# A change to a kernel

A Trainium2 kernel in Tile. Each change is traced through the code before it is run; then its result is given, and at the end why.

## The inputs

From the reference program:

~~~python
D_MODEL = 1024
BATCH = 1
SEQ = 256
DEPTH = 2
GRID_W = 64
CTX_LEN = 256
N_EVEN = (DEPTH + 1) // 2
N_ODD = DEPTH // 2
N_MOD = 9
NORM_EPS = 1e-6
MACARON = 0.5
FFN_HIDDEN = 256 * ((8 * D_MODEL // 3 + 255) // 256)
DA_HEADS = D_MODEL // 128
DA_HEAD_DIM = 64
DA_WIDTH = DA_HEADS * 2 * DA_HEAD_DIM
DA_SUBLN_EPS = 1e-5
Q_BLOCK = 128
ROPE_BASE = 10000.0
SSD_HEAD_DIM = 64
SSD_INNER = D_MODEL
SSD_HEADS = SSD_INNER // SSD_HEAD_DIM
SSD_GROUPS = 2
SSD_STATE = 128
SSD_CONV = 5
SSD_CHUNK = 128
SSD_CONV_DIM = SSD_INNER + 2 * SSD_GROUPS * SSD_STATE
SSD_NORM_EPS = 1e-5
SSD_DT_MIN = 0.001
SSD_DT_MAX = 0.1
EVEN_IN = 3 * DA_WIDTH + SSD_INNER + SSD_CONV_DIM + 2 * SSD_HEADS
EVEN_OUT = DA_WIDTH + SSD_INNER
TM_HEAD = 64
TM_HEADS = D_MODEL // TM_HEAD
TM_DECAY_LORA = 64
TM_AAA_LORA = 64
TM_MV_LORA = 32
TM_GATE_LORA = 160
TM_GN_EPS = 64e-5
kernel_name = 'hybrid_diffattn_ssd_rwkv7_macaron_dit'
_first_inputs = setup_inputs
_narrow_inputs = setup_inputs
~~~

The reference program's inputs, by name, type and shape:

~~~text
x: float32 [1, 256, 1024]
c: float32 [1, 1024]
ctx: float32 [1, 256, 1024]
c_ctx: float32 [1024]
ada_w: float32 [2, 1024, 9216]
ada_b: float32 [2, 9216]
norm_w: float32 [2, 6, 1024]
ffn_w_in: float32 [2, 2, 1024, 5632]
ffn_w_out: float32 [2, 2, 2816, 1024]
ev_w_in: float32 [1, 1024, 5664]
ev_w_out: float32 [1, 2048, 1024]
da_lambda: float32 [1, 4, 64]
da_subln: float32 [1, 128]
ssd_conv_w: float32 [1, 5, 1536]
ssd_conv_b: float32 [1, 1536]
ssd_dt_bias: float32 [1, 2, 16]
ssd_a_log: float32 [1, 2, 16]
ssd_d: float32 [1, 16]
ssd_norm: float32 [1, 1024]
tm_mu: float32 [1, 6, 1024]
tm_w_r: float32 [1, 1024, 1024]
tm_w_k: float32 [1, 1024, 1024]
tm_w_v: float32 [1, 1024, 1024]
tm_w_o: float32 [1, 1024, 1024]
tm_w0: float32 [1, 2, 1024]
tm_w1: float32 [1, 2, 1024, 64]
tm_w2: float32 [1, 2, 64, 1024]
tm_a0: float32 [1, 2, 1024]
tm_a1: float32 [1, 2, 1024, 64]
tm_a2: float32 [1, 2, 64, 1024]
tm_g1: float32 [1, 1024, 160]
tm_g2: float32 [1, 160, 1024]
tm_k_k: float32 [1, 1024]
tm_k_a: float32 [1, 1024]
tm_r_k: float32 [1, 1024]
tm_ln_w: float32 [1, 1024]
tm_ln_b: float32 [1, 1024]
tm_v0: float32 [0, 1024]
tm_v1: float32 [0, 1024, 32]
tm_v2: float32 [0, 32, 1024]
~~~

## The kernel

This version passes the check below. Parts that the changes do not touch are left out, as marked.

~~~python
from contextlib import ExitStack
import math
import numpy as np
import concourse.bass as bass
import concourse.tile as tile
from concourse import mybir
F32 = mybir.dt.float32
F32R = mybir.dt.float32r
AF = mybir.ActivationFunctionType
ALU = mybir.AluOpType
AX = mybir.AxisListType
PSUM = bass.MemoryType.PSUM
D = 1024
T = 512
NF = 2816
NMOD = 9
class Weights:
    def __init__(self, K, ahead_raw, ahead_split):
        self.K, self.items = K, []
        self.n_raw = self.n_split = self.n_used = 0
        self.raw, self.parts = {}, {}
        self.ahead_raw, self.ahead_split = ahead_raw, ahead_split
        self.limit = None
    def add(self, key, src, shape, pool=None):
        self.items.append((key, src, shape, pool))
    def _load(self):
        key, src, shape, pool = self.items[self.n_raw]
        t = self.K.raw.tile([128, shape[0], shape[1]], F32, tag="raw", name="raw")
        if isinstance(src, list):
            n = shape[1] // len(src)
            for j, a in enumerate(src):
# ... lines 32 to 34 left out
        self.raw[self.n_raw] = t
        self.n_raw += 1
    def _split(self):
        K, i = self.K, self.n_split
        key, src, shape, pool = self.items[i]
        raw = self.raw.pop(i)
        p, tag = (K.w, "w") if pool is None else (K.wx, "wx")
        hi = p.tile([128, shape[0], shape[1]], F32R, tag=tag, name="whi")
        lo = p.tile([128, shape[0], shape[1]], F32R, tag=tag, name="wlo")
        K.nc.scalar.copy(out=hi, in_=raw)
        K.nc.vector.tensor_tensor(out=lo, in0=raw, in1=hi.bitcast(F32), op=ALU.subtract)
        self.parts[i] = (hi, lo)
        self.n_split += 1
    def run_ahead(self, n_split=None):
        n = len(self.items) if self.limit is None else self.limit
        want = min(n, self.n_used + (self.ahead_split if n_split is None else n_split))
        while self.n_split < want:
            while self.n_raw <= self.n_split:
                self._load()
            self._split()
        while self.n_raw < min(n, self.n_split + self.ahead_raw):
            self._load()
    def get(self, key, ahead=None):
        assert self.items[self.n_used][0] == key, (self.items[self.n_used][0], key)
        i = self.n_used
        self.n_used += 1
        if self.n_split <= i:
            self.n_used = i
            self.run_ahead(1)
            self.n_used = i + 1
        self.run_ahead(ahead)
        return self.parts.pop(i)
class Kern:
    def __init__(self, ctx, tc, ins, out):
        self.ctx, self.tc, self.nc, self.ins, self.out = ctx, tc, tc.nc, ins, out
        nc = self.nc
        P = lambda name, bufs, **kw: ctx.enter_context(tc.tile_pool(name=name, bufs=bufs, **kw))
# ... lines 72 to 78 stand in the diff
        self.open_stream()
    def open_stream(self):
        from contextlib import ExitStack
        self.stream = ExitStack()
        P = lambda name, bufs: self.stream.enter_context(self.tc.tile_pool(name=name, bufs=bufs, side="right", reuse_waits="tile"))
        self.htp, self.raw, self.w = P("ht", 1), P("raw", 5), P("w", 8)
        self.hth = self.htp.tile([128, 8, T], F32R, name="hth")
        self.htl = self.htp.tile([128, 8, T], F32R, name="htl")
# ... lines 87 to 95 stand in the diff
        elif len(shape) == 3:
            v = v.rearrange("p (a b c) -> p a b c", a=shape[0], b=shape[1])
        return v
    def setup(self):
        nc, i = self.nc, self.ins
        self.ident = self.const.tile([128, 128], F32, name="ident")
        ones = self.const.tile([128, 128], F32, name="ones")
        self.ones = ones
        nc.gpsimd.memset(ones, 1.0)
        nc.gpsimd.affine_select(out=self.ident, in_=ones, pattern=[[-1, 128]], compare_op=ALU.is_equal,
                                fill=0.0, base=0, channel_multiplier=1)
        self.mhalf = self.const.tile([128, 16], F32, name="mhalf")
        nc.gpsimd.memset(self.mhalf, -0.5)
        rows = self.const.tile([16, 128], F32, name="crows")
        nc.sync.dma_start(out=rows[0:8, :], in_=i["c"].rearrange("b (k p) -> (b k) p", p=128))
        nc.sync.dma_start(out=rows[8:16, :], in_=i["c_ctx"].rearrange("(k p) -> k p", p=128))
        cs = self.const.tile([16, 128], F32, name="csilu")
# ... lines 113 to 121 stand in the diff
            nc.sync.dma_start(out=br[0:72, :], in_=i["ada_b"][l].rearrange("(m p) -> m p", p=128))
            nc.sync.dma_start(out=br[72:120, :], in_=i["norm_w"][l].rearrange("s (k p) -> (s k) p", p=128))
            pb = self.bank((120,))
            nc.tensor.transpose(pb, br[0:120, :], self.ident[0:120, 0:120])
            c = self.const.tile([128, 120], F32, name=f"cols{l}")
            nc.vector.tensor_copy(c, pb)
            self.bc.append(c[:, 0:72].rearrange("p (m k) -> p m k", m=9))
            self.nwc.append(c[:, 72:120].rearrange("p (s k) -> p s k", s=6))
    def load_x(self, tt):
        x = self.tmp.tile([128, D], F32, tag="xt", name="xt", bufs=2)
        if self.first:
            src = self.ins["ctx" if tt < 2 else "x"][0, (tt % 2) * 128:(tt % 2) * 128 + 128, :]
        else:
# ... lines 135 to 165 stand in the diff
            w = self.nwc[l][:, 2 * s, :].unsqueeze(2).to_broadcast([128, 8, 2])
            nc.vector.scalar_tensor_tensor(out=o, in0=o, scalar=1.0, in1=w, op0=ALU.add, op1=ALU.mult)
            self.g[l, s] = o
        else:
            w = self.nwc[l][:, 2 * s + 1, :].unsqueeze(2).to_broadcast([128, 8, 2])
# ... lines 171 to 177 stand in the diff
    def ada_gate(self, l, s):
        nc = self.nc
        o = self.gt[l, s]
        t = self.gate_pool.tile([128, 2, D], F32, tag="gate", name="gate", bufs=1)
        for r in range(2):
            for h in range(2):
                ps = self.bank((4, 128))
                for k in range(4):
                    nc.tensor.transpose(ps[:, k, :], o[:, 4 * h + k, r:r + 1].to_broadcast([128, 128]), self.ident)
                nc.scalar.copy(out=t[:, r, 512 * h:512 * h + 512], in_=ps.rearrange("p a b -> p (a b)"))
        self.gate[l, s] = t
    def rstd(self, src, eps, n, junk):
        nc = self.nc
        ss = self.small.tile([128, 1], F32, tag="ss", name="ss")
        nc.scalar.activation(out=junk, in_=src, func=AF.Square, accum_out=ss)
        ms = self.small.tile([128, 1], F32, tag="ms", name="ms")
        nc.gpsimd.tensor_scalar(out=ms, in0=ss, scalar1=1.0 / n, scalar2=eps, op0=ALU.mult, op1=ALU.add)
        r = self.small.tile([128, 1], F32, tag="rstd", name="rstd")
        nc.gpsimd.tensor_tensor(out=r, in0=ms, in1=self.mhalf[:, 0:1], op=ALU.pow)
        return r
    def pre(self, tt, l, s, x):
        nc, r = self.nc, (1 if tt < 2 else 0)
        xn = self.tmp.tile([128, D], F32, tag="xn", name="xn")
        rs = self.rstd(x, 1e-6, D, xn)
        nc.vector.tensor_scalar(out=xn, in0=x, scalar1=rs, scalar2=None, op0=ALU.mult)
        hf = self.tmp.tile([128, 8, 128], F32, tag="hf", name="hf")
        g, sh = self.g[l, s], self.sh[l, s]
        for h in range(2):
            ps = self.bank((4, 128))
            for k in range(4):
                nc.tensor.transpose(ps[:, k, :], xn[:, (4 * h + k) * 128:(4 * h + k + 1) * 128], self.ident)
            for k in range(4):
                kk = 4 * h + k
                nc.vector.tensor_scalar(out=hf[:, kk, :], in0=ps[:, k, :], scalar1=g[:, kk, r:r + 1],
                                        scalar2=sh[:, kk, r:r + 1], op0=ALU.mult, op1=ALU.add)
        c = slice(tt * 128, tt * 128 + 128)
        nc.scalar.copy(out=self.hth[:, :, c], in_=hf)
        nc.vector.tensor_tensor(out=self.htl[:, :, c], in0=hf, in1=self.hth[:, :, c].bitcast(F32), op=ALU.subtract)
    def post(self, tt, l, s, y, x, keep=True):
        nc, r = self.nc, (1 if tt < 2 else 0)
        xn = self.tmp.tile([128, D], F32, tag="xn", name="xn")
        rs = self.rstd(y, 1e-6, D, xn)
        nc.vector.scalar_tensor_tensor(out=y, in0=y, scalar=rs, in1=self.gate[l, s][:, r, :], op0=ALU.mult, op1=ALU.mult)
        nc.vector.tensor_tensor(out=x, in0=x, in1=y, op=ALU.add)
        if keep:
            nc.sync.dma_start(out=self.xres[tt * 128:tt * 128 + 128, :], in_=x)
    def mm3(self, out, wh, wl, xh, xl, start, stop):
        mm = self.nc.tensor.matmul
        mm(out, lhsT=wh, rhs=xh, start=start, stop=False)
# ... lines 227 to 233 stand in the diff
                for u in range(2):
                    for kh in range(2):
# ... lines 236 to 241 stand in the diff
                        self.W.add(("out", l, s, hf, k),
                                   wo[k * 128:k * 128 + 256, hf * 512:hf * 512 + 512].rearrange("(k p) c -> p k c", p=128), (2, 512))
            else:
                for j, k in enumerate(range(m0, m0 + n)):
                    self.W.add(("fin", l, s, k), wo[k * 128:k * 128 + 128, :].rearrange("p (a c) -> p a c", a=2), (2, 512),
                               pool="wx" if j < 2 else None)
    def ffn_in(self, l, s, m, c0, n, gh, gl):
        nc = self.nc
        sg = []
        for u in range(2):
            ws = [self.W.get(("in", l, s, m, u, kh)) for kh in range(2)]
            for q in range(2):
                ps = self.bank((n,))
                for k in range(8):
# ... lines 256 to 261 stand in the diff
                    sg.append(t)
                else:
                    t = sg[q]
                    nc.vector.tensor_tensor(out=t[:, 0:n], in0=t[:, 0:n], in1=ps, op=ALU.mult)
                    a = self.gp.tile([128, T], F32R, tag="g", name="gh")
                    b = self.gp.tile([128, T], F32R, tag="g", name="gl")
                    nc.scalar.copy(out=a[:, 0:n], in_=t[:, 0:n])
                    nc.vector.tensor_tensor(out=b[:, 0:n], in0=t[:, 0:n], in1=a[:, 0:n].bitcast(F32), op=ALU.subtract)
                    gh.append(a)
                    gl.append(b)
    def ffn(self, l, s, tts, epi):
        nc = self.nc
# ... lines 274 to 283 stand in the diff
                    for k in range(0, nk, 2):
                        wh, wl = self.W.get(("out", l, s, hf, m0 + k))
                        for q in range(2):
                            for t in range(len(tts)):
                                ts = slice(t * 128, t * 128 + 128)
                                self.mm3(acc[t], gh[k + q][:, ts], gl[k + q][:, ts], wh[:, q, :], wl[:, q, :],
                                         k + q == 0, k + q == nk - 1)
                    for t in range(len(tts)):
                        ya = self.ya[:, t, hf * 512:hf * 512 + 512]
                        if p == 0:
                            nc.scalar.copy(out=ya, in_=acc[t])
                        else:
                            nc.vector.tensor_tensor(out=ya, in0=ya, in1=acc[t], op=ALU.add)
            else:
                ws = [self.W.get(("fin", l, s, m0 + k), ahead=nk - 1 - k) for k in range(nk)]
                order = list(range(2, nk)) + [0, 1]
                prev = None
                for t, tt in enumerate(tts):
                    ts = slice(t * 128, t * 128 + 128)
                    x = self.load_x(tt)
                    acc = [self.bank() for _ in range(2)]
                    for ks in (order[:-2], order[-2:]):
                        for hf in range(2):
                            for k in ks:
                                self.mm3(acc[hf], gh[k][:, ts], gl[k][:, ts], ws[k][0][:, hf, :], ws[k][1][:, hf, :],
                                         k == order[0], k == order[-1])
                    if prev:
                        self.ffn_end(prev, epi)
                    prev = (t, tt, acc, x)
                self.W.run_ahead(2)
                self.ffn_end(prev, epi)
    def ffn_end(self, prev, epi):
        t, tt, acc, x = prev
        for hf in range(2):
            ya = self.ya[:, t, hf * 512:hf * 512 + 512]
            self.nc.vector.tensor_tensor(out=ya, in0=ya, in1=acc[hf], op=ALU.add)
        epi(tt, self.ya[:, t, :], x)
# ... lines 321 to 333 left out
def plan0(K):
    w, wo = K.ins["ev_w_in"][0], K.ins["ev_w_out"][0]
    add = K.W.add
# ... lines 337 to 352 left out
    for p, ks in enumerate(OUT0):
# ... lines 354 to 361 left out
def proj_fm(K, name, m, evac, n=T, c0=0):
    ws = [K.W.get((name, m, kh)) for kh in range(2)]
    for q in range(2):
        ps = K.bank((n,))
        for k in range(8):
            wh, wl = ws[k // 4]
# ... lines 368 to 370 left out
def mixer0(K, epi, dbg=None):
    tc, nc, ins = K.tc, K.nc, K.ins
    ctx = K.ctx_stack()
    with ctx:
# ... lines 375 to 377 left out
        scr_pool = pool("m0d", 1, space=bass.MemoryType.DRAM)
        xfm = [mp.tile([128, T], F32, name=f"xfm{q}") for q in range(8)]
        rq, rg = None, None
        vctx = K.ctx_stack()
        side = lambda s, name, bufs: tc.tile_pool(name=name, bufs=bufs, side=s, reuse_waits="tile")
        with side("right", "ssd", 1) as sp:
            with side("right", "ssdt", 1) as tp:
                st = ssd(K, c, sp, tp, scr_pool, xfm)
            with side("right", "ssdg", 1) as gp:
                for g in range(2):
                    ssd_group(K, c, gp, g, *st, xfm)
                vtm = vctx.enter_context(side("left", "m0v", 1)).tile([128, 4, D], F32, name="vtm")
# ... lines 390 to 393 left out
        op = ctx.enter_context(side("right", "m0o", 1))
        ofm = [op.tile([128, T], F32, name=f"ofm{h}") for h in range(8)]
        with side("left", "att", 2) as ap:
            rq = attention(K, c, op, ap, vtm, ofm)
        vctx.close()
        with side("left", "gt", 2) as gp:
            rg = ssd_gate(K, c, op, gp, xfm)
# ... lines 401 to 403 left out
        out0(K, c, mp, xfm, ofm, rq, rg, epi)
def consts0(K, mp):
    nc, ins = K.nc, K.ins
    c = {}
    for d, op_mult in enumerate((-1, 1)):
# ... lines 409 to 413 left out
    nc.sync.dma_start(out=rows[0:60, :], in_=ins["ssd_conv_w"][0].rearrange("k (m p) -> (k m) p", p=128))
    nc.sync.dma_start(out=rows[60:72, :], in_=ins["ssd_conv_b"][0].rearrange("(m p) -> m p", p=128))
    nc.sync.dma_start(out=rows[72:80, :], in_=ins["ssd_norm"][0].rearrange("(m p) -> m p", p=128))
    nc.sync.dma_start(out=rows[80:81, :], in_=ins["da_subln"])
    ps = K.bank((81,))
    nc.tensor.transpose(ps, rows[0:81, :], K.ident[0:81, 0:81])
# ... lines 420 to 429 left out
    nc.sync.dma_start(out=db, in_=ins["ssd_d"][0].partition_broadcast(128))
# ... lines 431 to 435 left out
    with nc.allow_non_contiguous_dma(reason="32 values"):
        nc.sync.dma_start(out=dtc[96:128, 0:1], in_=ins["ssd_dt_bias"][0].rearrange("d (h o) -> (d h) o", o=1))
        nc.sync.dma_start(out=dtc[96:128, 1:2], in_=ins["ssd_a_log"][0].rearrange("d (h o) -> (d h) o", o=1))
# ... lines 439 to 443 left out
    nc.sync.dma_start(out=lb, in_=ins["da_lambda"][0].partition_broadcast(128))
# ... lines 445 to 452 left out
    nc.vector.tensor_tensor(out=ls[:, 0:1], in0=ls[:, 3:4], in1=ls[:, 2:3], op=ALU.subtract)
# ... lines 454 to 456 left out
    nc.sync.dma_start(out=co, in_=ins["rope_cos"])
    nc.sync.dma_start(out=si, in_=ins["rope_sin"])
# ... lines 459 to 468 left out
def ssd(K, c, sp, tp, scr_pool, xfm):
    tc, nc, ins = K.tc, K.nc, K.ins
    (wh, wl) = K.W.get(("dt",))
    ps = K.bank()
# ... lines 473 to 475 left out
    u = tp.tile([128, 4, T], F32, name="dtw")
# ... lines 477 to 482 left out
    pt = K.bank((4, 2, 32))
    for t in range(4):
        for w in range(2):
            nc.tensor.transpose(pt[:, t, w, :], u[s, 2 + w, t * 128:t * 128 + 128], K.ident[s, s])
    dtm = sp.tile([128, 4, 2, 32], F32, name="dtm")
    nc.vector.tensor_copy(dtm, pt)
    pa = [K.bank((4, 16)) for _ in range(2)]
# ... lines 490 to 498 left out
    nc.vector.tensor_tensor(out=toend, in0=ptot, in1=acs, op=ALU.subtract)
# ... lines 500 to 502 left out
    rows = tp.tile([32, 2, T], F32, name="acsr")
# ... lines 504 to 508 left out
    scr = scr_pool.tile([32, T], F32, name="acscr")
    for d in range(2):
        nc.sync.dma_start(out=scr[d * 16:d * 16 + 16, :], in_=rows[d * 16:d * 16 + 16, d, :])
    bfm = [sp.tile([128, T], F32, name=f"bfm{g}") for g in range(2)]
    cfm = [sp.tile([128, T], F32, name=f"cfm{g}") for g in range(2)]
    btm = sp.tile([128, 2, 4, 128], F32, name="btm")
    xtm = [sp.tile([128, 4, 512], F32, name=f"xtm{g}") for g in range(2)]
    def to_tm(src, dst):
        pt = K.bank((4, 128))
        for t in range(4):
            nc.tensor.transpose(pt[:, t, :], src[:, t * 128:t * 128 + 128], K.ident)
        nc.scalar.copy(out=dst, in_=pt)
    def conv(m, ps):
# ... lines 522 to 524 left out
        nc.scalar.copy(out=xp[:, :, 2:258], in_=ps.rearrange("p (a b) -> p a b", a=2))
# ... lines 526 to 540 left out
def vproj(K, vtm, hf):
    nc = K.nc
    acc = [K.bank() for _ in range(4)]
    for k in range(0, 8, 2):
        wh, wl = K.W.get(("v", hf, k))
        for q in range(2):
            for t in range(4):
                ts = slice(t * 128, t * 128 + 128)
                K.mm3(acc[t], K.hth[:, k + q, ts], K.htl[:, k + q, ts], wh[:, q, :], wl[:, q, :], k + q == 0, k + q == 7)
    for t in range(4):
        nc.scalar.copy(out=vtm[:, t, hf * 512:hf * 512 + 512], in_=acc[t])
def ssd_group(K, c, sp, g, dtm, acs, toend, cdec, scr, bfm, cfm, btm, xtm, xfm):
# ... lines 553 to 555 left out
    for d, seq in ((0, (0, 1, 2, 3)), (1, (1, 0, 3, 2))):
        for n, t in enumerate(seq[:3]):
            cs = slice(d * 16 + g * 8, d * 16 + g * 8 + 8)
            xw = sp.tile([128, 8, 64], F32, tag="xw", name="xw", bufs=2)
            nc.vector.tensor_tensor(out=xw, in0=xtm[:, t, :].rearrange("p (h e) -> p h e", h=8),
                                    in1=toend[:, t, cs].unsqueeze(2).to_broadcast([128, 8, 64]), op=ALU.mult)
# ... lines 562 to 564 left out
            if n == 0:
                nc.scalar.copy(out=h, in_=ps)
            else:
                nc.vector.tensor_tensor(out=h, in0=hs[d, t], in1=cdec[:, t, cs].unsqueeze(2).to_broadcast([128, 8, 64]),
# ... lines 569 to 571 left out
    for t in range(4):
# ... lines 573 to 576 left out
        for d in range(2):
# ... lines 578 to 582 left out
            for h in range(8):
                col = d * 16 + g * 8 + h
                nc.vector.tensor_scalar(out=e[:, h, :], in0=ab[:, h, :], scalar1=acs[:, t, col:col + 1], scalar2=0.0,
                                        op0=ALU.subtract, op1=ALU.min)
# ... lines 587 to 591 left out
            mats.append(e)
            if (d, t) in [k for k in hs]:
# ... lines 594 to 596 left out
                offs.append((f, hs[d, t]))
        for q in range(4):
            py = K.bank((128,))
            terms = [(lambda h, e=e: (xtm[:, t, h * 64:h * 64 + 64], e[:, h, :])) for e in mats]
            terms += [(lambda h, f=f, s=s: (s[:, h, :], f[:, h, :])) for f, s in offs]
            for n, term in enumerate(terms):
                for hh in range(2):
                    l, r = term(2 * q + hh)
                    nc.tensor.matmul(py[64 * hh:64 * hh + 64, :], lhsT=l, rhs=r, start=(n == 0), stop=(n == len(terms) - 1))
            f = 4 * g + q
            nc.vector.scalar_tensor_tensor(out=xfm[f][:, ts], in0=xfm[f][:, ts], scalar=c["d"][:, f:f + 1], in1=py,
# ... lines 608 to 614 stand in the diff
            t = ap.tile([128, T], F32, tag=name, name=name, bufs=3)
            if name == "q":
                nc.scalar.activation(out=t, in_=ps, func=AF.Copy, scale=0.125)
            else:
                nc.scalar.copy(out=t, in_=ps)
            u = ap.tile([128, 256], F32, tag="rope", name="rope")
            nc.vector.stream_shuffle(u, t[:, 256:512], [(i + 16) % 32 for i in range(32)])
# ... lines 622 to 626 left out
    def probs(h, qt, nk):
# ... lines 628 to 631 left out
        for m in range(2):
# ... lines 633 to 636 left out
            p = ap.tile([128, T], F32, tag=f"p{m}", name=f"p{m}", bufs=2)
            nc.scalar.activation(out=p[:, 0:nk], in_=ps, func=AF.Exp, bias=mx[:, m:m + 1], accum_out=sm[:, m:m + 1])
            ps_.append(p)
# ... lines 640 to 645 left out
        pt = K.bank((nk // 128, 128))
        for j in range(nk // 128):
            nc.tensor.transpose(pt[:, j, :], p0[:, j * 128:j * 128 + 128], K.ident)
        return pt
    def head(h):
        for lat in range(2):
            nk = 512 if lat else 256
            at = ap.tile([128, 4, 256], F32, tag="at", name="at", bufs=2)
            for j in range(2):
                pt = probs(h, 2 * lat + j, nk)
                nc.scalar.copy(out=at[:, 0:nk // 128, j * 128:j * 128 + 128], in_=pt)
# ... lines 657 to 661 left out
        sq = ap.tile([128, T], F32, tag="sq", name="sq", bufs=2)
        nc.scalar.activation(out=sq, in_=ofm[h], func=AF.Square)
        nc.tensor.matmul(ssp[0:8, :], lhsT=c["ohc"][:, h, :], rhs=sq, start=(h == 0), stop=(h == 7))
# ... lines 665 to 669 left out
    rq = mp.tile([8, T], F32, name="rq")
    rms_rows(K, mp, ssp[0:8, :], rq, 128, 1e-5)
    return rq
def rms_rows(K, mp, ps, out, n, eps):
    nc = K.nc
    e = mp.tile([8, 1], F32, tag="epsr", name="epsr")
    nc.gpsimd.memset(e, eps)
    p = out.shape[0]
    nc.scalar.activation(out=out, in_=ps, func=AF.Sqrt, scale=1.0 / n, bias=e[0:p, :])
# ... lines 679 to 685 stand in the diff
        nc.vector.tensor_tensor(out=xfm[m], in0=xfm[m], in1=sz, op=ALU.mult)
        sq = gp.tile([128, T], F32, tag="sz", name="sq")
        nc.scalar.activation(out=sq, in_=xfm[m], func=AF.Square)
        nc.tensor.matmul(ssp[0:2, :], lhsT=c["ohc"][:, m // 4, 0:2], rhs=sq, start=(m == 0), stop=(m == 7))
    for m in (0, 2, 4, 6):
        proj_fm(K, "z", m, evac)
    rg = mp.tile([2, T], F32, name="rg")
    rms_rows(K, mp, ssp[0:2, :], rg, 512, 1e-5)
    return rg
def out0(K, c, mp, xfm, ofm, rq, rg, epi):
    tc, nc = K.tc, K.nc
    with tc.tile_pool(name="out0", bufs=1, reuse_waits="tile") as op:
        K.tmp = op
        K.gate_pool = op
        K.ya = op.tile([128, 4, D], F32, name="ya")
        K.ada_gate(0, 1)
        hl = {}
        def split(k):
# ... lines 704 to 710 left out
            a = op.tile([128, T], F32R, tag="oh", name="oh", bufs=6)
            b = op.tile([128, T], F32R, tag="ol", name="ol", bufs=6)
            nc.scalar.copy(out=a, in_=src)
            nc.vector.tensor_tensor(out=b, in0=src, in1=a.bitcast(F32), op=ALU.subtract)
            hl[k] = (a, b)
        for p, ks_ in enumerate(OUT0):
            for k in ks_:
                split(k)
            for hf in range(2):
                acc = [K.bank() for _ in range(4)]
                for k in ks_[::2]:
                    wh, wl = K.W.get(("eo", hf, k))
                    for q in range(2):
                        a, b = hl[k + q]
                        for t in range(4):
                            ts = slice(t * 128, t * 128 + 128)
                            K.mm3(acc[t], a[:, ts], b[:, ts], wh[:, q, :], wl[:, q, :], k + q == ks_[0], k + q == ks_[-1])
                for t in range(4):
                    ya = K.ya[:, t, hf * 512:hf * 512 + 512]
                    if p == 0:
                        nc.scalar.copy(out=ya, in_=acc[t])
                    else:
                        nc.vector.tensor_tensor(out=ya, in0=ya, in1=acc[t], op=ALU.add)
        for k in FIN0:
            split(k)
        ws = {k: K.W.get(("ef", k), ahead=FIN0[-1] - k) for k in FIN0}
        prev = None
        for tt in range(4):
            ts = slice(tt * 128, tt * 128 + 128)
            x = K.load_x(tt)
            acc = [K.bank() for _ in range(2)]
            for hf in range(2):
                for k in FIN0:
                    a, b = hl[k]
                    K.mm3(acc[hf], a[:, ts], b[:, ts], ws[k][0][:, hf, :], ws[k][1][:, hf, :], k == FIN0[0], k == FIN0[-1])
            if prev:
                K.ffn_end(prev, epi)
            prev = (tt, tt, acc, x)
        K.W.run_ahead(2)
        K.ffn_end(prev, epi)
# ... lines 751 to 754 left out
    same = (tau // L) == (t // L)
# ... lines 756 to 772 left out
def plan1(K):
    i, add = K.ins, K.W.add
# ... lines 775 to 785 left out
    K.stop1 = len(K.W.items)
def plan1b(K):
    w = K.ins["tm_w_o"][0]
    for k in range(8):
        K.W.add(("wo", k), w[k * 128:k * 128 + 128, :].rearrange("p (a c) -> p a c", a=2), (2, 512))
class Mixer1:
    def __init__(self, K, epi, dbg=None):
        self.K, self.tc, self.nc, self.ins, self.dbg = K, K.tc, K.nc, K.ins, dbg
        side = lambda s, name, bufs=1, **kw: K.tc.tile_pool(name=name, bufs=bufs, side=s, reuse_waits="tile", **kw)
        with K.ctx_stack() as ctx:
            self.mp = ctx.enter_context(side("left", "m1"))
            self.dp = ctx.enter_context(K.tc.tile_pool(name="m1d", bufs=1, space=bass.MemoryType.DRAM))
            self.consts()
            with side("left", "m1a") as self.ap:
                self.project()
            K.close_stream()
            with K.ctx_stack() as c2:
                self.g = c2.enter_context(side("left", "m1g"))
# ... lines 804 to 809 left out
            K.W.limit = None
            K.open_stream()
            with side("left", "m1o") as self.op:
                self.w_o(epi)
    def consts(self):
        nc, mp, i, K = self.nc, self.mp, self.ins, self.K
# ... lines 816 to 826 left out
        for n in ("k_k", "k_a", "r_k", "ln_w", "ln_b"):
            srcs.append((n, i["tm_" + n][0].rearrange("(k p) -> k p", p=128), 8))
        srcs.append(("a0", i["tm_a0"][0].rearrange("e (k p) -> (e k) p", p=128), 16))
# ... lines 830 to 833 left out
        ps = K.bank((104,))
        nc.tensor.transpose(ps, rows, K.ident[0:104, 0:104])
# ... lines 836 to 843 left out
        self.scr = {n: self.dp.tile([D, T if n != "r" else 256], F32, name=f"scr_{n}") for n in "kvr"}
        self.t1 = [mp.tile([128, T], F32, name=f"t1{d}") for d in range(2)]
# ... lines 846 to 849 left out
        self.a1 = mp.tile([128, T], F32, name="a1o")
        self.sg1 = [mp.tile([128, 256], F32, name=f"sg1{j}") for j in range(2)]
        self.rinv = mp.tile([16, T], F32, name="rinv")
        self.oscr = self.dp.tile([D, 256], F32, name="oscr")
    def project(self):
        K, nc, ap = self.K, self.nc, self.ap
# ... lines 856 to 859 left out
        for s in range(2):
            c = slice(s * 256, s * 256 + 256)
            for k in range(8):
# ... lines 863 to 865 left out
                nc.vector.scalar_tensor_tensor(out=xx[:, k, s], in0=xx[:, k, s], scalar=0.5, in1=h, op0=ALU.mult, op1=ALU.subtract)
        second = (ap.tile([128, 8, T], F32R, name="mixh"), ap.tile([128, 8, T], F32R, name="mixl"))
        sets = [second, (K.hth, K.htl)]
        mu = self.col["mu"]
        def mix(j, idx, streams):
            mh, ml = sets[j % 2]
            for s in streams:
                c = slice(s * 256, s * 256 + 256)
                for k in range(8):
# ... lines 875 to 877 left out
                    nc.scalar.copy(out=mh[:, k, c], in_=m)
                    nc.vector.tensor_tensor(out=ml[:, k, c], in0=m, in1=mh[:, k, c].bitcast(F32), op=ALU.subtract)
            return mh, ml
        def proj(name, mh, ml, streams, evac):
            c0, n = streams[0] * 256, 256 * len(streams)
            for m in (0, 2, 4, 6):
                ws = [K.W.get((name, m, kh)) for kh in range(2)]
                for q in range(2):
                    ps = K.bank((n,))
                    for k in range(8):
                        wh, wl = ws[k // 4]
                        K.mm3(ps, wh[:, k % 4, q * 128:q * 128 + 128], wl[:, k % 4, q * 128:q * 128 + 128],
                              mh[:, k, c0:c0 + n], ml[:, k, c0:c0 + n], k == 0, k == 7)
                    evac(m + q, ps, n)
        def single(key, mh, ml, c0, n):
            wh, wl = K.W.get(key)
            ps = K.bank((n,))
# ... lines 895 to 901 stand in the diff
                nc.scalar.copy(out=t[:, 0:n], in_=ps)
                nc.sync.dma_start(out=self.scr[name][m * 128:m * 128 + 128, :], in_=t[:, 0:n])
                if name == "k":
                    sq = ap.tile([128, T], F32, tag="sq", name="sq", bufs=2)
                    nc.scalar.activation(out=sq, in_=t, func=AF.Square, scale=self.col["k_k"][:, m:m + 1])
                    nc.tensor.matmul(ssk[0:16, :], lhsT=self.oh[:, m, :], rhs=sq, start=(m == 0), stop=(m == 7))
# ... lines 908 to 911 left out
        nc.scalar.activation(out=self.rinv, in_=ssk[0:16, :], func=AF.Sqrt)
# ... lines 913 to 919 left out
        ps = single(("w1",), mh, ml, 0, T)
# ... lines 921 to 924 left out
        ps = single(("a1",), mh, ml, 0, T)
        nc.scalar.copy(out=self.a1, in_=ps)
        mh, ml = mix(5, 5, lat)
        ps = single(("g1", 0), mh, ml, 256, 256)
        nc.scalar.activation(out=self.sg1[0], in_=ps, func=AF.Sigmoid)
        ps = single(("g1", 32), mh, ml, 256, 256)
        nc.scalar.activation(out=self.sg1[1][96:128, :], in_=ps[96:128, :], func=AF.Sigmoid)
    def prep(self, fg, lat):
        K, nc, g = self.K, self.nc, self.g
        W = 128 if lat else 64
        tk = slice(256 * lat, 256 * lat + 256)
        self.ST = ST = [g.tile([128, 8, 4, W], F32, tag=f"st{par}", name=f"st{par}") for par in range(2)]
        self.AB = AB = g.tile([128, 32, W], F32, tag="ab", name="ab")
# ... lines 938 to 944 left out
        for d in range(2):
# ... lines 946 to 948 left out
            nc.sync.dma_start(out=w2[64 * d:64 * d + 64, :], in_=self.ins["tm_w2"][0, d][:, fc])
            nc.sync.dma_start(out=w2[o:o + 1, :], in_=self.ins["tm_w0"][0, d:d + 1, fc])
# ... lines 951 to 957 left out
            sig.append(s)
        a2 = g.tile([128, 512], F32, tag="a2", name="a2")
        nc.sync.dma_start(out=a2, in_=self.ins["tm_a2"][0].rearrange("e r d -> (e r) d")[:, fc])
        if lat:
            self.bonus = g.tile([128, 4, 256], F32, tag="bonus", name="bonus")
        for q in range(4):
# ... lines 964 to 980 left out
            for d in range(2):
# ... lines 982 to 985 left out
                for w in range(5):
                    n = 128 if w < 4 else 64
                    out = pv[0][:, w, :] if w < 4 else pv[1][0:64, :]
                    nc.tensor.transpose(out, v[d][:, 64 * w:64 * w + n], K.ident)
                nc.scalar.copy(out=VP[64:128, fd], in_=pv[0][64:128, :, 0:64])
                nc.scalar.copy(out=VP[0:64, fd, 0:3], in_=pv[0][0:64, 1:4, 64:128])
                nc.scalar.copy(out=VP[0:64, fd, 3], in_=pv[1][0:64, 64:128])
# ... lines 993 to 1025 left out
                for par in range(2):
                    p, o = slice(64 * par, 64 * par + 64), slice(64 - 64 * par, 128 - 64 * par)
                    ps = K.bank((4, W))
# ... lines 1029 to 1031 left out
                    nc.scalar.copy(out=AB[p, 4 * fd:4 * fd + 4, :], in_=ps[p])
                    nc.scalar.copy(out=ST[par][o, fd], in_=ps[o])
                    nw = W // 64
                    msk = lambda x, base: nc.gpsimd.affine_select(
                        out=x, in_=x, pattern=[[0, 4], [1, x.shape[2] // 64], [1, 64]], compare_op=ALU.is_ge, fill=0.0,
# ... lines 1037 to 1040 left out
                    pt = K.bank((4, 64))
                    for c in range(4):
                        nc.tensor.transpose(pt[:, c, :], bk[p, c, par:par + 2, :].rearrange("p a t -> p (a t)"), K.ident[p, p])
                    nc.vector.tensor_copy(BT[par][:, fd], pt)
# ... lines 1045 to 1054 left out
        nc.vector.tensor_tensor(out=Lg[:, :, 0, 0:3], in0=Lg[:, :, 0, 0:3], in1=Lg[:, :, 1, 1:4], op=ALU.subtract)
# ... lines 1056 to 1058 left out
    def invert(self):
        K, nc, g = self.K, self.nc, self.g
# ... lines 1061 to 1069 left out
        tmp = g.tile([128, 32, 32], F32, tag="invt", name="invt")
        for j in range(31):
            n, w = 31 - j, j + 1
            t = tmp[:, 0:n, 0:w]
            nc.vector.tensor_tensor(out=t, in0=a[:, j + 1:32, j:j + 1].to_broadcast([128, n, w]),
                                    in1=x[:, j:j + 1, 0:w].to_broadcast([128, n, w]), op=ALU.mult)
            nc.vector.tensor_tensor(out=x[:, j + 1:32, 0:w], in0=x[:, j + 1:32, 0:w], in1=t, op=ALU.subtract)
        self.XT = XT = g.tile([128, 32, 64], F32, tag="xt", name="xt")
# ... lines 1078 to 1086 left out
        for hb in range(2):
# ... lines 1088 to 1093 left out
            for par in range(2):
                r1 = slice(64 * par + 32, 64 * par + 64)
                nc.scalar.copy(out=cp[r1, us, :], in_=ps[r1])
# ... lines 1097 to 1104 left out
    def recur(self, fg, lat):
        K, nc, g = self.K, self.nc, self.g
# ... lines 1107 to 1112 left out
        def new_sv(d, c):
            t = []
            for par in range(2):
# ... lines 1116 to 1118 left out
                t.append(s)
# ... lines 1120 to 1129 left out
        for c in range(4):
            for d in range(2):
# ... lines 1132 to 1138 left out
                nc.scalar.copy(out=z, in_=pz)
# ... lines 1140 to 1145 left out
                for par in range(2):
# ... lines 1147 to 1150 left out
                    uv.append(t)
# ... lines 1152 to 1183 left out
                            seen.add(n)
                if not (lat and c == 3) and c < 3:
                    sv[d] = nxt
    def output(self, fg):
        K, nc, g = self.K, self.nc, self.g
        y = self.y
        g2 = [g.tile([128, 512], F32, tag=f"g2{j}", name=f"g2{j}") for j in range(2)]
# ... lines 1191 to 1197 stand in the diff
            nc.tensor.matmul(pm, lhsT=self.blk, rhs=y[:, q, :], start=True, stop=True)
            nc.vector.scalar_tensor_tensor(out=y[:, q, :], in0=pm, scalar=-1.0 / 64, in1=y[:, q, :], op0=ALU.mult, op1=ALU.add)
            sq = g.tile([128, 256], F32, tag="eex", name="ysq", bufs=2)
            nc.scalar.activation(out=sq, in_=y[:, q, :], func=AF.Square)
            nc.tensor.matmul(pss[0:16, :], lhsT=self.oh[:, ft, :], rhs=sq, start=(q == 0), stop=(q == 3))
        rr = g.tile([16, 256], F32, tag="rr", name="rr")
        nc.scalar.activation(out=rr, in_=pss[0:16, :], func=AF.Sqrt, scale=1.0 / 64, bias=self.eps[0:16, :])
# ... lines 1205 to 1222 left out
    def w_o(self, epi):
        K, nc, op = self.K, self.nc, self.op
        K.tmp = K.gate_pool = op
        K.ya = op.tile([128, 2, D], F32, name="ya")
        K.ada_gate(1, 1)
        oh, ol = [], []
        for k in range(8):
# ... lines 1230 to 1232 left out
            nc.scalar.copy(out=a, in_=o)
            nc.vector.tensor_tensor(out=b, in0=o, in1=a.bitcast(F32), op=ALU.subtract)
            oh.append(a)
            ol.append(b)
        acc = [[K.bank() for _ in range(2)] for _ in range(2)]
        for k in range(4):
            wh, wl = K.W.get(("wo", k))
            for t in range(2):
                ts = slice(t * 128, t * 128 + 128)
                for hf in range(2):
                    K.mm3(acc[t][hf], oh[k][:, ts], ol[k][:, ts], wh[:, hf, :], wl[:, hf, :], k == 0, k == 3)
        for t in range(2):
            for hf in range(2):
                nc.scalar.copy(out=K.ya[:, t, hf * 512:hf * 512 + 512], in_=acc[t][hf])
        ws = {k: K.W.get(("wo", k), ahead=7 - k) for k in range(4, 8)}
        prev = None
        for t in range(2):
            ts = slice(t * 128, t * 128 + 128)
            x = K.load_x(2 + t)
            acc = [K.bank() for _ in range(2)]
            for hf in range(2):
                for k in range(4, 8):
                    K.mm3(acc[hf], oh[k][:, ts], ol[k][:, ts], ws[k][0][:, hf, :], ws[k][1][:, hf, :], k == 4, k == 7)
            if prev:
                K.ffn_end(prev, epi)
# ... lines 1258 to 1288 stand in the diff
        K.W.limit = K.stop1
        K.setup()
        def step(l, s, l2, s2):
            def epi(tt, y, x):
                K.post(tt, l, s, y, x)
                K.pre(tt, l2, s2, x)
            return epi
        def last(tt, y, x):
# ... lines 1297 to 1306 stand in the diff
_INS = ['x', 'c', 'ctx', 'c_ctx', 'ada_w', 'ada_b', 'norm_w', 'ffn_w_in', 'ffn_w_out', 'ev_w_in', 'ev_w_out', 'da_lambda',
        'da_subln', 'ssd_conv_w', 'ssd_conv_b', 'ssd_dt_bias', 'ssd_a_log', 'ssd_d', 'ssd_norm', 'tm_mu', 'tm_w_r', 'tm_w_k',
        'tm_w_v', 'tm_w_o', 'tm_w0', 'tm_w1', 'tm_w2', 'tm_a0', 'tm_a1', 'tm_a2', 'tm_g1', 'tm_g2', 'tm_k_k', 'tm_k_a',
        'tm_r_k', 'tm_ln_w', 'tm_ln_b']
_OUT = ((1, 256, 1024), 'float32')
def kernel(**inputs):
# ... lines 1313 to 1315 left out
    arrays, ins = {}, {}
    consts = dict(zip(("rope_cos", "rope_sin"), rope_tables()), wkv_consts=consts_wkv(), wkv_sel=sel_wkv())
    for name in _INS + list(consts):
        a = np.ascontiguousarray(consts[name] if name in consts else inputs[name])
        arrays[f"in_{name}_dram"] = a
        ins[name] = nc.dram_tensor(f"in_{name}_dram", a.shape, mybir.dt.from_np(a.dtype), kind="ExternalInput").ap()
    out = nc.dram_tensor("out_0_dram", _OUT[0], mybir.dt.from_np(np.dtype(_OUT[1])), kind="ExternalOutput").ap()
    with tile.TileContext(nc) as tc:
        model(tc, nc, ins, out)
    r = run_bass_kernel_spmd(nc, [arrays], core_ids=[0])
    return r.results[0]["out_0_dram"]
~~~

## The check

Each version is built for the chip and then run in the instruction-level simulator with its race detector on. The run must end, and the outputs must be finite and agree with the reference within bounds. A version can fail by a data race, a semaphore race, a deadlock, NaN or inf, wrong values, a read of memory that it has not written, or a refusal by the build. The simulator fills memory that was never written with NaN and refuses most reads of bytes that still belong to an earlier tile. Tile gives a tile its slot at its first write; tiles of one tag take their slots in the order in which the code first writes them, while other ready work may be reordered; a deadlock over slots is found when the kernel is built.

## Change 1, to the kernel above

~~~diff
--- before.py
+++ after.py
@@ -72,7 +72,8 @@
         self.const = P("const", 1)
         self.small = P("small", 6)
         self.raw = self.w = None
-        self.ps = P("ps", 8, space=PSUM)
+        self.ps = P("ps", 6, space=PSUM)
+        self.acc = P("acc", 2, space=PSUM)
         self.xres = ctx.enter_context(tc.tile_pool(name="xres", bufs=1, space=bass.MemoryType.DRAM)).tile([T, D], F32, name="xres")
         self.first = True
         self.W = Weights(self, 4, 4)
@@ -87,9 +88,9 @@
     def close_stream(self):
         assert self.W.n_raw == self.W.n_used
         self.stream.close()
-    def bank(self, shape=(512,), name="ps"):
+    def bank(self, shape=(512,), name="ps", long=False):
         n = int(np.prod(shape))
-        t = self.ps.tile([128, 512], F32, tag="b", name=name)
+        t = (self.acc if long else self.ps).tile([128, 512], F32, tag="b", name=name)
         v = t[:, 0:n]
         if len(shape) == 2:
             v = v.rearrange("p (a b) -> p a b", a=shape[0])
@@ -113,9 +114,15 @@
         nc.scalar.activation(out=cs, in_=rows, func=AF.Silu)
         ps = self.bank((16,))
         nc.tensor.transpose(ps, cs, self.ident[0:16, 0:16])
-        self.cs = self.const.tile([128, 8, 32], F32, name="cs")
-        nc.gpsimd.memset(self.cs, 0.0)
-        nc.vector.tensor_copy(self.cs[:, :, 0:2].rearrange("p k r -> p r k"), ps.rearrange("p (r k) -> p r k", r=2))
+        csf = self.const.tile([128, 8, 4], F32, name="csf")
+        self.cs = self.const.tile([128, 8, 128], F32R, name="cs")
+        z = self.raw.tile([128, 8, 128], F32, tag="raw", name="csz")
+        nc.gpsimd.memset(z, 0.0)
+        nc.vector.tensor_copy(csf[:, :, 0:2].rearrange("p k r -> p r k"), ps.rearrange("p (r k) -> p r k", r=2))
+        nc.vector.tensor_copy(z[:, :, 0:2], csf[:, :, 0:2])
+        nc.scalar.copy(out=self.cs, in_=z)
+        nc.vector.tensor_tensor(out=csf[:, :, 2:4], in0=csf[:, :, 0:2], in1=self.cs[:, :, 0:2].bitcast(F32), op=ALU.subtract)
+        nc.scalar.copy(out=self.cs[:, :, 2:4], in_=csf[:, :, 2:4])
         self.bc, self.nwc = [], []
         for l in range(2):
             br = self.small.tile([128, 128], F32, tag="brow", name="brow", bufs=1)
@@ -135,31 +142,36 @@
             src = self.xres[tt * 128:tt * 128 + 128, :]
         self.nc.sync.dma_start(out=x, in_=src)
         return x
-    def ada_raw(self, l, m):
+    def ada_plan(self, l, m, k):
+        self.W.add(("ada", l, m, k), self.ins["ada_w"][l, k * 128:(k + 1) * 128, m * D:(m + 1) * D]
+                   .rearrange("p (a c) -> p a c", a=2), (2, 512))
+    def ada_chunk(self, l, m, k):
+        if k == 0:
+            self.ada_ps = [self.bank(long=True) for _ in range(2)]
+        ws = self.W.get(("ada", l, m, k))
+        for w in range(2):
+            for h in range(2):
+                self.nc.tensor.matmul(self.ada_ps[h], lhsT=self.cs[:, k, :], rhs=ws[w][:, h, :],
+                                      start=(k == 0 and w == 0), stop=(k == 7 and w == 1))
+        if k == 7:
+            self.ada_mod(l, m)
+    def ada_raw(self):
         nc = self.nc
-        ps = self.bank((256,))
+        r = self.raw.tile([128, 1024], F32, tag="raw", name="adar")[0:4, :]
+        for h in range(2):
+            nc.scalar.copy(out=r[:, 512 * h:512 * h + 512], in_=self.ada_ps[h][0:4, :])
+        pt = self.bank((8, 4))
         for k in range(8):
-            a = self.ada.tile([128, 1024], F32, tag="ada", name="ada")
-            nc.sync.dma_start(out=a, in_=self.ins["ada_w"][l, k * 128:(k + 1) * 128, m * D:(m + 1) * D])
-            for j in range(4):
-                nc.tensor.matmul(ps[32 * j:32 * j + 32, :], lhsT=self.cs[:, k, :], rhs=a[:, 256 * j:256 * j + 256],
-                                 start=(k == 0), stop=(k == 7))
-        r = self.small.tile([128, 256], F32, tag="adar", name="adar", bufs=2)
-        nc.scalar.copy(out=r, in_=ps)
-        pt = self.bank((2, 128))
-        for h in range(2):
-            nc.tensor.transpose(pt[:, h, :], r[:, 128 * h:128 * h + 128], self.ident)
-        c = self.small.tile([128, 8, 2], F32, tag="adac", name="adac", bufs=2)
-        nc.vector.tensor_copy(c.rearrange("p (j h) r -> p h j r", h=2),
-                              pt.rearrange("p h (j q) -> p h j q", q=32)[:, :, :, 0:2])
-        return c
+            nc.tensor.transpose(pt[:, k, :], r[:, 128 * k:128 * k + 128], self.ident[0:4, 0:4])
+        return pt
     def ada_mod(self, l, m):
         nc = self.nc
         s, kind = divmod(m, 3)
-        c = self.ada_raw(l, m)
+        c = self.ada_raw()
         b = self.bc[l][:, m, :].unsqueeze(2).to_broadcast([128, 8, 2])
-        o = self.small.tile([128, 8, 2], F32, tag=f"mod{kind}", name=f"mod{kind}", bufs=3)
-        nc.vector.tensor_tensor(out=o, in0=c, in1=b, op=ALU.add)
+        o = self.small.tile([128, 8, 2], F32, tag=f"mod{kind}", name=f"mod{kind}", bufs=6)
+        nc.vector.tensor_tensor(out=o, in0=c[:, :, 0:2], in1=b, op=ALU.add)
+        nc.vector.tensor_tensor(out=o, in0=o, in1=c[:, :, 2:4], op=ALU.add)
         if kind == 0:
             self.sh[l, s] = o
         elif kind == 1:
@@ -171,7 +183,7 @@
             nc.vector.scalar_tensor_tensor(out=o, in0=o, scalar=1.0 if s == 1 else 0.5, in1=w,
                                            op0=ALU.mult, op1=ALU.mult)
             self.gt[l, s] = o
-    sh, g, gt, gate = {}, {}, {}, {}
+    sh, g, gt, gate, slots = {}, {}, {}, {}, {}
     def ctx_stack(self):
         from contextlib import ExitStack
         return ExitStack()
@@ -227,7 +239,13 @@
         mm(out, lhsT=wh, rhs=xl, start=False, stop=False)
         mm(out, lhsT=wl, rhs=xh, start=False, stop=stop)
     PARTS = ((0, 8), (8, 8), (16, 6))
-    def ffn_plan(self, l, s):
+    def ffn_plan(self, l, s, mods=()):
+        chunks = [(*m, k) for m in mods for k in range(8)]
+        slots = [[] for _ in range(44)]
+        for i, ch in enumerate(chunks):
+            slots[i * 44 // len(chunks)].append(ch)
+        self.slots[l, s] = slots
+        slots = iter(slots)
         wi, wo = self.ins["ffn_w_in"][l, s // 2], self.ins["ffn_w_out"][l, s // 2]
         for p, (m0, n) in enumerate(self.PARTS):
             for m in range(m0, m0 + n, 2):
@@ -236,6 +254,9 @@
                         c0 = u * NF + m * 128
                         self.W.add(("in", l, s, m, u, kh),
                                    wi[kh * 512:kh * 512 + 512, c0:c0 + 256].rearrange("(k p) c -> p k c", p=128), (4, 256))
+                    for _ in range(2):
+                        for ch in next(slots):
+                            self.ada_plan(*ch)
             if p < 2:
                 for hf in range(2):
                     for k in range(m0, m0 + n, 2):
@@ -256,6 +277,8 @@
                     wh, wl = ws[k // 4]
                     self.mm3(ps, wh[:, k % 4, q * 128:q * 128 + 128], wl[:, k % 4, q * 128:q * 128 + 128],
                              self.hth[:, k, c0:c0 + n], self.htl[:, k, c0:c0 + n], k == 0, k == 7)
+                for ch in self.slots[l, s].pop(0):
+                    self.ada_chunk(*ch)
                 if u == 0:
                     t = self.tmp.tile([128, T], F32, tag="sg", name="sg", bufs=3)
                     nc.scalar.activation(out=t[:, 0:n], in_=ps, func=AF.Silu)
@@ -274,10 +297,10 @@
         c0, n = tts[0] * 128, len(tts) * 128
         for p, (m0, nk) in enumerate(self.PARTS):
             gh, gl = [], []
+            if p == 2:
+                self.ada_gate(l, s)
             for m in range(m0, m0 + nk, 2):
                 self.ffn_in(l, s, m, c0, n, gh, gl)
-                if self.todo:
-                    self.ada_mod(*self.todo.pop(0))
             if p < 2:
                 for hf in range(2):
                     acc = [self.bank() for _ in tts]
@@ -608,7 +631,7 @@
                                            op0=ALU.mult, op1=ALU.add)
 def attention(K, c, mp, ap, vtm, ofm):
     nc = K.nc
-    ssp = K.bank((T,), name="attss")
+    ssp = K.bank((T,), name="attss", long=True)
     qk = {}
     def rope(name):
         def evac(m, ps):
@@ -679,7 +702,7 @@
     nc.vector.reciprocal(out=out, in_=out)
 def ssd_gate(K, c, mp, gp, xfm):
     nc = K.nc
-    ssp = K.bank((T,), name="ssdss")
+    ssp = K.bank((T,), name="ssdss", long=True)
     def evac(m, ps):
         sz = gp.tile([128, T], F32, tag="sz", name="sz")
         nc.scalar.activation(out=sz, in_=ps, func=AF.Silu)
@@ -895,7 +918,7 @@
             for k in range(8):
                 K.mm3(ps, wh[:, k, :], wl[:, k, :], mh[:, k, c0:c0 + n], ml[:, k, c0:c0 + n], k == 0, k == 7)
             return ps
-        ssk = K.bank((T,), name="ssk")
+        ssk = K.bank((T,), name="ssk", long=True)
         def store(name):
             def evac(m, ps, n):
                 t = ap.tile([128, T], F32, tag="st", name="st", bufs=3)
@@ -1191,7 +1214,7 @@
         fc = slice(fg * 512, fg * 512 + 512)
         nc.sync.dma_start(out=g2[0], in_=self.ins["tm_g2"][0, 0:128, fc])
         nc.sync.dma_start(out=g2[1][96:128, :], in_=self.ins["tm_g2"][0, 128:160, fc])
-        pss = K.bank((256,), name="gnss")
+        pss = K.bank((256,), name="gnss", long=True)
         for q in range(4):
             ft = 4 * fg + q
             pm = K.bank((256,))
@@ -1258,31 +1281,29 @@
             prev = (t, 2 + t, acc, x)
         K.W.run_ahead(2)
         K.ffn_end(prev, epi)
-def run_ffn(K, l, s, tts, epi, mods=()):
-    mods = list(mods)
+def run_ffn(K, l, s, tts, epi):
     side = lambda name, bufs: K.tc.tile_pool(name=name, bufs=bufs, side="left", reuse_waits="tile")
-    with side("tmp", 1) as K.tmp, side("gp", 16) as K.gp, side("wx", 4) as K.wx, side("ada", 2) as K.ada:
+    with side("tmp", 1) as K.tmp, side("gp", 16) as K.gp, side("wx", 4) as K.wx:
         K.gate_pool = K.tmp
         K.ya = K.tmp.tile([128, len(tts), D], F32, name="ya")
         if K.first:
             for m in range(2):
-                K.ada_mod(0, m)
+                for k in range(8):
+                    K.ada_chunk(0, m, k)
             for tt in range(4):
                 K.pre(tt, 0, 0, K.load_x(tt))
-            K.W.run_ahead()
-            K.ada_mod(0, 2)
-        K.ada_gate(l, s)
-        K.todo = mods
         K.ffn(l, s, tts, epi)
         K.first = False
-        assert not K.todo
 def model(tc, nc, ins, out):
     with ExitStack() as ctx:
         K = Kern(ctx, tc, ins, out)
-        K.ffn_plan(0, 0)
+        for m in range(2):
+            for k in range(8):
+                K.ada_plan(0, m, k)
+        K.ffn_plan(0, 0, [(0, m) for m in range(2, 8)])
         plan0(K)
-        K.ffn_plan(0, 2)
-        K.ffn_plan(1, 0)
+        K.ffn_plan(0, 2, [(0, 8)] + [(1, m) for m in range(4)])
+        K.ffn_plan(1, 0, [(1, m) for m in range(4, 9)])
         plan1(K)
         plan1b(K)
         K.ffn_plan(1, 2)
@@ -1297,10 +1318,10 @@
             K.post(tt, 1, 2, y, x, keep=False)
             nc.sync.dma_start(out=out[0, (tt - 2) * 128:(tt - 1) * 128, :], in_=x)
         every, lat = [0, 1, 2, 3], [2, 3]
-        run_ffn(K, 0, 0, every, step(0, 0, 0, 1), [(0, m) for m in (3, 4, 5, 6, 7, 8)])
+        run_ffn(K, 0, 0, every, step(0, 0, 0, 1))
         mixer0(K, step(0, 1, 0, 2))
-        run_ffn(K, 0, 2, every, step(0, 2, 1, 0), [(1, m) for m in (0, 1, 2, 3, 4)])
-        run_ffn(K, 1, 0, every, step(1, 0, 1, 1), [(1, m) for m in (5, 6, 7, 8)])
+        run_ffn(K, 0, 2, every, step(0, 2, 1, 0))
+        run_ffn(K, 1, 0, every, step(1, 0, 1, 1))
         Mixer1(K, step(1, 1, 1, 2))
         run_ffn(K, 1, 2, lat, last)
         K.stream.close()
~~~

### Trace

1. Hunks in order.
- PSUM pool `ps` goes from 8 to 6 banks; new pool `acc` has 2 banks; `bank(long=True)` draws on `acc`.
- `setup`: `cs` becomes `[128,8,128]` F32R, staged through `z` (tag `raw`) and `csf`.
- `ada_plan`/`ada_chunk`: `ada_w` goes through `Weights` (tags `raw`, `w`) as `(2,512)` items and accumulates into two `acc` banks.
- `ada_raw`: `adar` takes tag `raw`; `pt` is `bank((8,4))` from `ps`.
- `ada_mod`: two adds from `c`; `mod*` bufs 3 to 6.
- `ffn_plan`/`ffn_in`: chunks spread over 44 slots, popped after each `q` group.
- `ffn`: `ada_gate` moves to `p == 2`.
- `attss`, `ssdss`, `ssk`, `gnss` move to `acc`.
- `run_ffn`/`model`: pool `ada` removed; modulation lists regrouped.

2. Is `cs` fully written? `memset(z, 0.0)` covers `z`, the copy fills columns 0:2, and `scalar.copy(out=self.cs, in_=z)` writes all 128 columns. `csf[:, :, 2:4]` is written by the subtract before it is copied into `cs[:, :, 2:4]`. GpSimd touches only SBUF. `self.raw` exists, since `__init__` ends with `open_stream()`. Closed.

3. New operands. The chunk matmul has lhsT `[128,128]` F32R, rhs `[128,512]` F32R and an output of one whole bank; each `h` has its own bank with a single `start` at `k == 0 and w == 0`. The transposes read `r[:, 128k:128k+128]` on partitions 0:4, which the two copies write, and fill `pt[:, k, 0:4]`. Each add in `ada_mod` has one PSUM input (`c`), the other input being `b` or `o` in SBUF; the Trainium skill, PSUM — Partial Sum Buffer, allows VectorE one PSUM tensor input, and both adds keep to it.

4. Do plan and use agree on key order? 22 `m` values in pairs give 11 trips, times 2 `u`, times 2 `q`: 44 slots. The plan adds `kh0`, `kh1`, then two slots; `ffn_in` gets `kh0`, `kh1`, then pops one slot per `q`. Slot index is 4·(m/2) + 2u + q, so even slots are `q = 0`. For `ffn_plan(1, 2)` the list is empty and the division never runs. The key assert holds.

5. Is each modulation made before use? `ada_gate(0,0)` needs (0,2), finished at chunk 7, slot 7·44//48 = 6, before `p == 2` starts at slot 32. `ada_gate(0,2)` needs (0,8), chunk 7 of 40, slot 7. `pre(0,1)` needs (0,3), (0,4); `pre(0,2)` needs (0,6), (0,7); `pre(1,0)` needs (1,0), (1,1); `pre(1,1)` needs (1,3), (1,4). All are complete before the `epi` that reads them.

6. How far ahead is the weight stream when `adar` is written? `Weights(self, 4, 4)`: after `get` of item i, `n_used = i+1`, the code has split items up to i+4 and loaded raws up to i+8. `ada_mod` runs directly after the `k == 7` get, so `adar` is written, in tag `raw` order, after raw i+8. With `P("raw", 5)`, `adar` gets a slot only once at most four raws remain, i+5..i+8, so raw i+4 must be released. A raw is released by its split, which writes `whi` and `wlo`: two of the 8 slots of `P("w", 8)`.

7. The first two modulations, in `run_ffn` with `K.first`. At i = 7 (chunk (0,0,7)) items 0..7 are released by their matmuls, which need only `cs` and `ada_ps`. Items 8..11 then take 8 `w` slots, raws 12..15 take 4 slots, `adar` takes the fifth. At i = 15 the same count holds with items 16..19. It fits with nothing spare.

8. The first `k == 7` inside `ffn_in`: chunk (0,2,7), slot 6, which is m = 2, u = 1, q = 0. Slot numbers of neighbours: chunk 6 gives 264//48 = 5, chunk 8 gives 352//48 = 7, chunk 9 gives 396//48 = 8. The items after i are therefore:
- i+1: `("ada",0,3,0)`
- i+2, i+3: `("in",0,0,4,0,0)`, `("in",0,0,4,0,1)`
- i+4: `("ada",0,3,1)`

The two items in `ws` for (m = 2, u = 1) are read again by the `q = 1` matmuls and hold 4 `w` slots until then.

9. Can the `q = 1` matmuls run early and free them? Their output is `ps = self.bank((n,))`, tag `b` in pool `ps`. The code writes `pt = self.bank((8, 4))`, same pool and tag, inside the `q = 0` trip, before it. Tiles of one tag are first written in code order, so the `q = 1` bank comes after the first transpose into `pt`, and that transpose reads `adar`. The four slots stay held until `adar` is written.

10. Can the other four `w` slots turn over? Item i is released by its matmuls. Items i+1 and i+2 then take the four slots. Item i+1 is read by `k == 0` matmuls into a new `self.ada_ps` pair; `acc` has 2 banks, and both are held until `nc.scalar.copy(out=r[...], in_=self.ada_ps[h][0:4, :])` runs, which is the write of `adar`. Item i+2 is read by matmuls into a later tag `b` tile, also behind `pt`. Neither is released, so `whi` of item i+3 finds no slot.

11. The cycle. Raw i+3 is not split and stays live. Raws i+3..i+7 fill all 5 `raw` slots; raw i+8 cannot load, and `adar` is ordered behind it. `adar` waits on the splits of i+3 and i+4; these wait on `w` slots; the `w` slots wait on the `q = 1` matmuls and on the readers of i+1 and i+2; all of those wait on `adar`. Before the change `adar` had its own tag in `small`, so it stood outside the `raw` order. None of these items uses `wx`, which serves only `fin` items. The cycle holds on every schedule.

12. A `k == 7` in an odd slot, such as chunk 15 at slot 13, comes after the `q = 1` matmuls, so `ws` is free and the count of step 7 applies. Chunk 39 at slot 35 is alike. Slot 6 comes first in the program.

13. PSUM at 6 banks. The `out` phase holds 4 `acc` tiles; the `fin` phase holds 2 current and 2 previous, leaving 2 for `pre`. `vproj`, `out0` and `w_o` hold 4. The bank use of `ssd`, `prep` and `recur` is partly in lines left out. Each FFN finishes whole modulations, so `acc` is free when `attss`, `ssdss`, `ssk` or `gnss` is first written.

14. SBUF. `z` and `adar` are 4096 bytes, the size of the other `raw` tiles. `cs` grows from 1024 to 4096 bytes; the old `adar` (2048 bytes), `adac` and pool `ada` (8192 bytes) go. The total cannot be formed from the printed lines.

15. Weighing. Operands, key order and data readiness close. The slot cycle of steps 8 to 11 is certain on the printed counts and arises in the first FFN, ahead of any bank shortage in the mixers. A deadlock over slots is found when the kernel is built, so the forecast is that the build reports a deadlock at the `adar` copy of modulation (0,2), through tags `raw`, `w` and `b`.

Verdict before the run: it deadlocks (chance of passing: 10 in 100).

### Result

The version deadlocked.

~~~text
DeadlockException: Deadlock detected!
Tile xt_3252 (needed by I-3253, InstDMACopy from kernel.py::143) is waiting for a slot of tag 'xt' (without tag= or offset=, a tile's tag is its name) of pool 'tmp' (bufs=2); all of that tag's slots are held by xt_3131, xt_3171.
Tile ps_847 (needed by I-855, InstMatmult from kernel.py::154) is waiting for a slot of tag 'b' of pool 'acc' (bufs=2); all of that tag's slots are held by ps_515, ps_516.
Tile whi_760 (needed by I-762, InstTensorCopy from kernel.py::44) is waiting for a slot of tag 'w' of pool 'w' (bufs=8); all of that tag's slots are held by whi_668, whi_674, whi_742, whi_754, wlo_669, wlo_675, wlo_743, wlo_755.
Tile raw_795 (needed by I-796, InstDMACopy from kernel.py::34) is waiting for a slot of tag 'raw' (without tag= or offset=, a tile's tag is its name) of pool 'raw' (bufs=5); all of that tag's slots are held by raw_678, raw_709, raw_746, raw_758, raw_764.
If the tiles on a line above must be live at the same time, raise bufs= for their tag or give some of them another tag.
  line 1344, in kernel: with tile.TileContext(nc) as tc:
~~~

## Trying a fix

Steps 8 to 11 hold: `whi_760` is i+3, `raw_678` to `raw_764` are i+3 to i+7, `raw_795` is i+8, and `ps_515`, `ps_516` await the `adar` copies. `adar` needs a slot outside `raw`; `tmp` is open wherever `ada_chunk` runs.

~~~diff
--- before.py
+++ after.py
@@ -158,5 +158,5 @@
     def ada_raw(self):
         nc = self.nc
-        r = self.raw.tile([128, 1024], F32, tag="raw", name="adar")[0:4, :]
+        r = self.tmp.tile([128, 1024], F32, tag="adar", name="adar")[0:4, :]
         for h in range(2):
             nc.scalar.copy(out=r[:, 512 * h:512 * h + 512], in_=self.ada_ps[h][0:4, :])
~~~

`adar` now waits only for the previous `adar`'s transposes, so the two `acc` banks clear and the `w` slots turn over. It adds 4096 bytes to `tmp`, while the removed `ada` pool gave back 8192 there. What remains open is whether six `ps` banks serve `ssd`, `prep` and `recur`, partly left out, and whether the larger `cs` fits beside the mixers. Passing looks likely. Chance of passing: 76 in 100.

The patched version passed the check.

The run confirms that a slot outside `raw` breaks the cycle, with six `ps` banks and the larger `cs` kept; the patched version was not run on a chip. The patch cures the fault and gives up the shared slot, 4096 bytes in `tmp`. "`adar` now waits only for the previous `adar`'s transposes" is true of its slot; its copies still wait for the `ada_ps` matmuls.

## Why change 1 failed

The check's rule decides it: tiles of one tag are first written in the order in which the code writes them. A scratch tile in `raw` is therefore ordered behind every load that `run_ahead` has written, although it needs none of the data of raws i+1 to i+8. Before the change `adar` had a tag of its own in `small` with `bufs=2`, so evacuating a modulation did not depend on the split of a later item.

On a chip. The build stops while the instructions are being ordered, so no program exists and nothing reaches a chip.

The trace in hindsight. Steps 8 to 11 decided it. Step 10, "Items i+1 and i+2 then take the four slots", holds: the stuck split is at i+3 and the stuck load at i+8. Step 15's forecast of the report was off in form: the message does not name the `adar` copy, and it names tag `b` for pool `acc`, not for pool `ps`. Steps 13 and 14 rested on left-out lines; the patched version, which keeps 6 `ps` banks and the larger `cs`, settles both for the check.

To carry over. When a scratch tile is moved into the tag of a prefetched stream, count the stream's tiles that the code writes ahead of it against `bufs`, and check whether any of their releases depends on that scratch tile, through its data or through the slots or the write order of another tag.
